# A change to a kernel

A Trainium2 kernel in raw Bass. Each change is traced through the code before it is run; then its result is given, and at the end why.

## The inputs

From the reference program:

~~~python
D_MODEL = 1024
BATCH = 1
SEQ = 512
DEPTH = 1
N_HEADS = 8
HEAD_DIM = 64
ATTN_WIDTH = N_HEADS * HEAD_DIM
KV_RANK = 128
IDX_HEADS = 8
IDX_DIM = 64
TOPK_MAX = 256
Q_BLOCK = 128
CHUNK = 128
GMLP_GROUPS = 4
GMLP_GROUP_DIM = 128
GMLP_WIDTH = GMLP_GROUPS * GMLP_GROUP_DIM
NUM_BUCKETS = 32
MAX_DISTANCE = 128
N_GROUPS = 4
EXPERTS_PER_GROUP = 8
N_EXPERTS = N_GROUPS * EXPERTS_PER_GROUP
TOP_K_INNER = 2
D_FF_EXPERT = 256
EPS = 1e-6
IN_SIZES = (ATTN_WIDTH, KV_RANK, IDX_HEADS * IDX_DIM, IDX_DIM, IDX_HEADS, GMLP_WIDTH, GMLP_WIDTH, D_MODEL, D_MODEL)
IN_COLS = ATTN_WIDTH + KV_RANK + IDX_HEADS * IDX_DIM + IDX_DIM + IDX_HEADS + 2 * GMLP_WIDTH + 2 * D_MODEL
DEPTH_2 = 2
N_HEADS_2 = 16
ATTN_WIDTH_2 = N_HEADS_2 * HEAD_DIM
DILATED_PATTERNS = ((128, 1), (512, 4), (2048, 16))
N_GROUPS_2 = len(DILATED_PATTERNS)
FOX_Q_BLOCK = 128
ROT_DIM = HEAD_DIM // 4
ROPE_THETA = 500000.0
D_FF = -(-8 * D_MODEL // (3 * 256)) * 256
RMS_EPS = 1e-6
NEG_INF = -1e30
def setup_inputs(seed=0):
    out = dict(first_inputs(seed))
    for name, value in second_inputs(seed + 1).items():
        if name != "x":
            out[name + "_2"] = value
    return out
def setup_inputs(seed=0):
    import zlib
    import numpy as np
    out = dict(_drawn_inputs(seed))
    spreads = {}
    factors = {'kv_norm_g': 4.367,
     'ln_v_g': 8.0,
     'ln_v_b': 5.228,
     'b_spatial': 8.0,
     'norm1_g': 3.17,
     'router_expert_b': 2.69,
     'final_norm_g': 4.301,
     'a_norm_2': 8.0,
     'b_norm_2': 6.675,
     'final_norm_2': 7.146,
     'ffn_norm_2': 5.805}
    for name, (base, spread) in spreads.items():
        noise = np.random.default_rng([zlib.crc32(name.encode()), seed]).standard_normal(out[name].shape)
        drawn = base * np.exp(spread * noise) if base else spread * noise
        out[name] = __import__('jax').numpy.asarray(drawn.astype(out[name].dtype))
    for name, factor in factors.items():
        out[name] = (out[name] * factor).astype(out[name].dtype)
    return out
~~~

## The kernel

This version passes the check below. Parts that the changes do not touch are left out, as marked.

~~~python
import concourse.bass as bass
from concourse import mybir
from contextlib import ExitStack
F32 = mybir.dt.float32
F32R = mybir.dt.float32r
I32 = mybir.dt.int32
ALU = mybir.AluOpType
ACT = mybir.ActivationFunctionType
AXX = mybir.AxisListType.X
P = 128
T = 512
NT = T // P
D = 1024
KD = D // P
HALF = 512
HH = 8
DH = 64
NE = 32
NG = 4
# ... lines 20 to 29 left out
R = 64
SLOTS = 50
TRIPS = SLOTS // 2 - 1
# ... lines 33 to 49 left out
B_DIL = 25
# ... lines 51 to 58 left out
QUAD = 4
NORM_IN, NORM_MOE, NORM_A, NORM_F0, NORM_B, NORM_F1 = range(6)
def two_blocks_kernel(nc, a):
    ctx = ExitStack()
    def at(name, kb, shape, dt=F32):
        return nc.alloc_sbuf_tensor_at(name, shape, dt, offset=int((kb + 16) * 1024))
    X = at("X", 1, [P, NT, D])
# ... lines 66 to 75 left out
    gg = small("gg", [P, KD])
    r12 = small("r12", [P, 2, NT])
    rstd2 = small("rstd2", [P, NT])
# ... lines 79 to 85 left out
    rms = small("rms", [P, NT])
    rstd = small("rstd", [P, NT])
    ids = small("ids", [P, 2 * NT], I32)
    gate_w = small("gate_w", [P, 2, NT])
# ... lines 90 to 98 left out
    rsum = small("rsum", [P, 32])
    rinv = small("rinv", [P, 32])
# ... lines 101 to 114 left out
    h_high = at("h_high", 77, [P, KD, T], F32R)
    h_low = at("h_low", 93, [P, KD, T], F32R)
    AR = 109
    xn = at("xn", AR + 80, [P, NT, D])
    band = at("band", AR + 16, [P, HH, BAND])
    qT = at("qT", AR, [P, 4, T])
    qi_first = at("qi_first", AR + 8, [P, 4, T], F32R)
    qi_last = at("qi_last", AR + 36, [P, 4, T], F32R)
    PT = at("PT", AR + 94, [P, 2, T])
# ... lines 124 to 126 left out
    KT = at("KT", AR + 8, [P, 4, T])
    V = at("V", AR + 24, [P, NT, HALF])
# ... lines 129 to 132 left out
    toep = at("toep", AR + 64, [P, HH, T])
# ... lines 134 to 141 left out
    idx_r = at("idx_r", AR + 80, [P, NT, T], F32R)
# ... lines 143 to 149 stand in the diff
    u_high = at("u_high", 9, [P, 4, T], F32R)
    w_uk = at("w_uk_s", 13, [P, HALF])
    w_uv = at("w_uv_s", 15, [P, HALF])
    g_wide = at("g_wide", AR + 72, [P, D])
# ... lines 154 to 190 left out
    xg = at("xg", 29, [R, 2, D])
# ... lines 192 to 196 left out
    het = at("het", AR + 87, [P, 2, R])
    y_out = at("y_out", AR + 88, [R, 2, D])
    y_in = at("y_in", AR, [P, 2, NT, D])
    gw1 = at("gw1", AR + 32, [P, D])
# ... lines 201 to 214 left out
    fqT = [at("fqT0", AR, [P, 2, T]), at("fqT1", AR + 12, [P, 2, T])]
    fkT = [at("fkT0", AR + 4, [P, 2, T]), at("fkT1", AR + 16, [P, 2, T])]
    fV = [at("fV0", AR + 8, [P, NT, QUAD * DH]), at("fV1", AR + 20, [P, NT, QUAD * DH])]
# ... lines 218 to 223 stand in the diff
    fw_split = at("fw_split", AR + 40.5, [P, KD, 32], F32R)
# ... lines 225 to 230 left out
    d_band = nc.dram_tensor("d_band", [HH, P * BAND], F32, kind="Internal").ap()
    d_rows = nc.dram_tensor("d_rows", [2 * T, D], F32, kind="Internal").ap()
# ... lines 233 to 239 stand in the diff
    TB = bank[4:6]
    SB = bank[6:8]
# ... lines 242 to 245 left out
    def sem(name):
        return ctx.enter_context(nc.semaphore(name))
# ... lines 248 to 263 left out
    phase_done = sem("phase_done")
# ... lines 265 to 268 left out
    nm_root = sem("nm_root")
    nm_rows = sem("nm_rows")
    turned = sem("turned")
    turn_high = sem("turn_high")
    turn_free = sem("turn_free")
# ... lines 274 to 301 left out
    at_scores = sem("at_scores")
# ... lines 303 to 312 stand in the diff
    at_done = sem("at_done")
# ... lines 314 to 356 left out
    m_down = sem("m_down")
# ... lines 358 to 363 stand in the diff
    dl_rot = sem("dl_rot")
# ... lines 365 to 404 left out
    tile_loaded = [tile0_loaded, tile1_loaded, tile2_loaded, tile3_loaded]
# ... lines 406 to 415 left out
    GROUP_ORDER = [1, 2, 0]
# ... lines 417 to 433 left out
    PICKS_AFTER = [2, 1, 2, 1, 2, 1, 2, 2, 1, 2] + [1, 1, 2] * 4 + [0, 0] + [1] * 4
    PICKS = [list(range(sum(PICKS_AFTER[:u]), sum(PICKS_AFTER[:u + 1]))) for u in range(33)]
    GATE_STEPS = [2] * 32
    FOX_STEPS = [4] * 8 + [3] * 8
    OUT_STEPS = [3] * 8 + [2] * 8
    GATE_ENDS = [KD * (i + 1) for i in range(8)]
    FOX_ENDS = [KD * (i + 1) for i in range(8)]
    OUT_ENDS = [4 * (i + 1) for i in range(8)] + [32 + 2 * (i + 1) for i in range(8)]
    AO_FILL = [("chunk", c) for c in range(4)] + [("first", h, t) for h in range(2) for t in range(NT)]
    AO_FILL.insert(10, ("tile", 0))
    AO_FILL += [("last", 0, 0), ("tile", 1), ("last", 1, 0), ("last", 0, 1), ("tile", 2), ("last", 1, 1),
                ("last", 0, 2), ("tile", 3), ("last", 1, 2), ("last", 0, 3), ("last", 1, 3)]
    AO_LENGTH = [4 if f[0] in ("first", "last") else 1 for f in AO_FILL]
    AO_ENDS = [sum(AO_LENGTH[:i + 1]) for i in range(len(AO_FILL))]
    AO_STEPS = [0, 0, 2, 2, 4, 4, 4, 4, 4, 4, 4, 5, 5, 5, 4, 4]
    def groups_after(steps, ends):
        done = [sum(steps[:u + 1]) for u in range(len(steps))] + [max(ends)]
        return [[i for i, e in enumerate(ends) if (done[u - 1] if u else 0) < e <= done[u]] for u in range(len(done))]
# ... lines 452 to 455 left out
        return OUT_LAST[g - 16] + (6, 2)
# ... lines 457 to 462 stand in the diff
        return t[:, chunk, tile:T:NT]
    @block.sync
    def _(sp):
# ... lines 466 to 472 left out
        def load_wide(n, w, k0, col):
            dst = shaped(raw, n % 2, 4)
            load(n, n % 2, [(dst[:, 2 * i:2 * i + 2, :],
                             by_k(w)[:, k0 + 2 * i:k0 + 2 * i + 2, col:col + 512]) for i in range(2)])
# ... lines 477 to 525 left out
        for half in range(2):
# ... lines 527 to 583 left out
        sp.dma_start(gw1[:, :], a["final_norm_g"].partition_broadcast(P)).then_inc(gains_loaded, 16)
# ... lines 585 to 589 left out
        next_down(2 * n_less2 + 1, 1)
# ... lines 591 to 602 stand in the diff
# ... lines 603 to 620 left out
        for v in range(6):
            for kind in range(3):
# ... lines 623 to 634 stand in the diff
                    if v % 3 == 2 and kind == 1 and kh == 0:
                        stored_rows(v // 3, 0)
                    if v == 3 and kind == 1 and kh == 0:
                        stored_sums(0)
                        stored_rows(0, 1)
        for half in range(2):
# ... lines 641 to 680 left out
# ... lines 681 to 687 stand in the diff
# ... lines 688 to 693 left out
        for kh in range(2):
# ... lines 695 to 698 left out
        for t in range(NT):
            sp.wait_ge(nm_rows, 7 * NT + t + 1)
# ... lines 701 to 703 left out
    def _(pe):
        def phase_mark():
            pe.drain().then_inc(phase_done, 1)
# ... lines 707 to 727 left out
        def keep_clock(n, place=SB[1], cols=512):
            for _ in range(n):
                pe.matmul(place[:, 0:cols], ident, cst[:, 0:cols], start=True, stop=True)
        chunk = [0]
        def turn(tiles):
            m = chunk[0]
            chunk[0] += 1
            if m >= 2:
                pe.wait_ge(turn_free, m - 1)
            for t, src in enumerate(tiles):
                last = pe.transpose(TB[m % 2][:, t * P:(t + 1) * P], src, ident)
            last.then_inc(turned, 1)
# ... lines 740 to 782 left out
        def tall(n, j0, before=None):
# ... lines 784 to 827 left out
        for kh in range(2):
# ... lines 829 to 840 left out
        unit = 0
# ... lines 842 to 881 left out
        pe.wait_ge(turn_free, chunk[0])
        pe.wait_ge(ix_relu, (NT - 1) * HH)
# ... lines 884 to 890 stand in the diff
                qt, h = divmod(u, heads)
                if u >= deep:
                    pe.wait_ge(at_max, base + u - deep + 2)
                for i in range(2):
                    rows = slice(DH * i, DH * i + DH)
                    pe.matmul(S3[i][:, 0:(qt + 1) * P], q_[rows, h // 2, qt * P:(qt + 1) * P],
                              k_[rows, h // 2, 0:(qt + 1) * P], start=True, stop=False)
                for i in range(2):
# ... lines 899 to 905 stand in the diff
                    last = pe.transpose(T3[u % deep][:, kt * P:(kt + 1) * P],
                                        sc_[:, u % 3, kt * P:(kt + 1) * P], ident)
# ... lines 908 to 930 stand in the diff
                for step in steps[first:first + each[u] + each[u + 1]]:
                    step()
# ... lines 933 to 939 stand in the diff
        pe.wait_ge(masks_made, 1)
        def late_gate(i, k):
# ... lines 942 to 950 left out
            last = pass3(G[2 + i % 2][:, :], (wh[:, k, cc], wl[:, k, cc]),
                         (h_high[:, k, :], h_low[:, k, :]), k == 0, k == KD - 1)
            if k == KD - 1:
                last.then_inc(in_out, 1)
        def picked(qt, h):
# ... lines 956 to 962 stand in the diff
        for b in range(4):
# ... lines 964 to 970 stand in the diff
                elif m == 1:
                    pe.wait_ge(at_done, NT)
                for k in range(4):
                    cc = slice(m * P, (m + 1) * P)
# ... lines 975 to 980 stand in the diff
            for kh in range(2):
                if half == 0:
                    pe.wait_ge(pj_low, 4 * kh + 4)
# ... lines 984 to 988 left out
                by_rows(B_WOUT + 2 * half + kh, 4, (merged_high[kh], merged_low[kh]), 0, 4, G, wait_free, wo_out,
# ... lines 990 to 992 left out
        pe.wait_ge(turn_free, chunk[0])
# ... lines 994 to 1029 left out
        m_gath = [m_gath0, m_gath1]
# ... lines 1031 to 1056 left out
        def down(j, b, uses, come=None):
# ... lines 1058 to 1064 left out
            pe.wait_ge(m_y, j + 1)
            for c in range(2):
# ... lines 1067 to 1074 stand in the diff
            rows_come(b, 1)
# ... lines 1076 to 1088 left out
        pe.wait_ge(m_he, 2 * n_trips)
        pe.matmul(SB[1][0:R, 0:R], ident[:, 0:R], ident[:, 0:R], start=True, stop=True)
# ... lines 1091 to 1098 stand in the diff
        def project(v, i, between=None):
            kind, q = divmod(i, 4)
            pair, kh = slot_parts(v, q)
# ... lines 1102 to 1125 left out
        def project_values(v, first, between=None):
# ... lines 1127 to 1179 left out
        first = chunk[0]
        first_turns(X, lambda n: pe.wait_ge(y_summed, n))
# ... lines 1182 to 1187 stand in the diff
            project(0, i)
        project_values(0, 8)
        unit0 = 32
        for v in range(6):
# ... lines 1192 to 1194 left out
            units = NT * per_tile
# ... lines 1196 to 1216 left out
            def times_values(u):
                t, q = divmod(u, per_tile)
                pe.wait_ge(at_copied, unit0 + u + 1)
                if q == 0:
                    pe.wait_ge(at_done, NT * (v + 1) + t - 1)
                for e in range(hu):
                    h = first_head(q, hu) + 2 * e
                    keys = ([t, t - 1] if t else [0, 0]) if g == 0 else [t]
                    for z, kt in enumerate(keys):
                        o = (e * len(keys) + z) * P
                        last = pe.matmul(G[t % 2][:, h * DH:(h + 1) * DH], dPT[:, u % 3, o:o + P],
                                         dV[:, v % 2, kt, h * DH:(h + 1) * DH], start=(z == 0), stop=(z == len(keys) - 1))
                if q == per_tile - 1:
                    last.then_inc(at_out, 1)
# ... lines 1231 to 1379 left out
        def diagonal(qt, h):
# ... lines 1381 to 1400 left out
        for r in range(4):
            pe.wait_ge(fo_evac, 8 * (r + 1))
            if r < 3:
# ... lines 1404 to 1415 stand in the diff
        for g in range(16, 24):
# ... lines 1417 to 1424 left out
    def _(act):
        def phase_mark():
            act.drain().then_inc(phase_done, 1)
# ... lines 1428 to 1430 left out
        def split_high(n, slot, uses):
            act.wait_ge(raw_loaded[slot], 32 * uses)
            act.activation(w_high[:, slot, :], raw[:, slot, :], ACT.Copy).then_inc(high_done, 1)
# ... lines 1434 to 1440 left out
        def norm_tile(q, t, ready, count):
            act.wait_ge(ready, count)
            act.activation(xn[:, t, :], X[:, t, :], ACT.Square, accum_out=ss[:, t:t + 1]).then_inc(nm_squares, 1)
            act.wait_ge(nm_squares, q + 1)
            act.activation(rms[:, t:t + 1], ss[:, t:t + 1], ACT.Sqrt, bias=eps_col[:, :], scale=1.0 / D)\
               .then_inc(nm_root, 1)
        def second_squares(t):
            act.wait_ge(nm_rows, 2 * NT + t + 1)
            act.activation(y_in[:, 1, t, :], xn[:, t, :], ACT.Square, accum_out=ss[:, t:t + 1]).then_inc(nm_squares, 1)
            act.wait_ge(nm_squares, 3 * NT + t + 1)
            act.activation(rms[:, t:t + 1], ss[:, t:t + 1], ACT.Sqrt, bias=eps_col[:, :], scale=1.0 / D)\
               .then_inc(nm_root, 1)
        def root_table():
            act.activation(eps_root[:, :], eps_col[:, :], ACT.Sqrt)
        chunk = [0]
        def turned_high(dst, scale=None):
            m = chunk[0]
            chunk[0] += 1
            act.wait_ge(turned, m + 1)
            kw = {} if scale is None else {"scale": scale}
            act.activation(dst, TB[m % 2][:, :], ACT.Copy, **kw).then_inc(turn_high, 1)
# ... lines 1462 to 1536 left out
        for m in range(4):
            act.wait_ge(kv_out, m + 1)
            act.activation(KT[:, m, :], G[m][:, :], ACT.Copy).then_inc(kv_copied, 1)
        phase_end(1)
# ... lines 1541 to 1547 stand in the diff
                act.wait_ge(at_turned, base + u + 1)
                act.activation(pt_[:, u % deep, 0:k], T3[u % deep][:, 0:k], ACT.Copy).then_inc(at_copied, 1)
            def unit(u):
                k = (u // heads + 1) * P
                act.wait_ge(at_max, base + u + 1)
                act.activation(sc_[:, u % 3, 0:k], sc_[:, u % 3, 0:k], ACT.Exp, bias=nmx[:, u:u + 1], scale=-1.0,
# ... lines 1554 to 1561 stand in the diff
                    empty(i)
                if u == NT * heads - 1:
# ... lines 1564 to 1571 stand in the diff
        def take_gate(i):
            act.wait_ge(in_out, 28 + i + 1)
            act.activation(gates[:, 8 + i, :], G[2 + i % 2][:, :], ACT.Copy).then_inc(in_evac, 1)
        def gate_blocks(i):
            if i % 2:
                ahead(B_GATES + 4 + i // 2)
            if 2 <= i < 6:
                act.wait_ge(gm_mul, i - 1)
                act.activation(u_high[:, i - 2, :], uT[:, i - 2, :], ACT.Copy).then_inc(gm_high, 1)
# ... lines 1581 to 1589 stand in the diff
            act.wait_ge(pj_sum, c + 1)
            act.activation(merged_high[c // 4][:, c % 4, :], gates[:, c, :], ACT.Copy).then_inc(pj_high, 1)
# ... lines 1592 to 1689 left out
        split_high(B_DIL, B_DIL % 2, B_DIL // 2 + 1)
# ... lines 1691 to 1709 stand in the diff
            pair, kh = slot_parts(v, q)
            for t in (2 * pair, 2 * pair + 1) if kh else ():
# ... lines 1712 to 1716 left out
        def next_block(v, i):
            kind, q = divmod(i, 4)
            pair, kh = slot_parts(v, q)
# ... lines 1720 to 1724 left out
        def after_group(f):
            what = AO_FILL[f]
            if what[0] == "chunk":
                act.wait_ge(ao_out, f + 1)
                act.activation(h_high[:, what[1], :], G[2 + f % 2][:, :], ACT.Copy).then_inc(ao_high, 1)
            elif what[0] == "tile":
                act.wait_ge(ao_out, f + 1)
                act.activation(h_high[:, 4:8, what[1] * P:what[1] * P + P],
                               G[2 + f % 2][:, :].rearrange("p (k n) -> p k n", k=4), ACT.Copy).then_inc(ao_high, 1)
# ... lines 1734 to 1740 stand in the diff
        unit0 = 32
        for v in range(6):
# ... lines 1743 to 1747 left out
            units = NT * per_tile
            def copy(u):
                act.wait_ge(at_turned, unit0 + u + 1)
                act.activation(dPT[:, u % 3, :], TB[u % 2][:, :], ACT.Copy).then_inc(at_copied, 1)
# ... lines 1752 to 1755 left out
            def unit(u):
                act.wait_ge(at_max, unit0 + u + 1)
                for e in range(hu):
                    col = HH * (u // per_tile) + first_head(u % per_tile, hu) + 2 * e
                    last = act.activation(dsc[:, u % 3, e * w:(e + 1) * w], dsc[:, u % 3, e * w:(e + 1) * w],
                                          ACT.Exp, bias=nmx[:, col:col + 1], accum_out=sums[:, col:col + 1])
                last.then_inc(at_prob, 1)
                if g == 0 and u and u % per_tile == 0:
                    merge_weights(u // per_tile - 1)
                if g == 0 and u == units - 1:
                    merge_weights(NT - 1)
# ... lines 1767 to 1802 left out
            norm_tile(NT * 4 + t, t, ao_free, AO_FILL.index(("last", 1, t)) + 1)
# ... lines 1804 to 1850 left out
        def fox_blocks(r, i):
            if i in (1, 3, 7):
                ahead(B_FOX + 3 * r + min(i // 2, 2))
        def out_ahead(g):
# ... lines 1855 to 1861 left out
        act.activation(lgT[:, :], SB[0][0:32, :], ACT.Copy).then_inc(fo_high, 1)
# ... lines 1863 to 1865 left out
        act.activation(fe[:, :, :], fe[:, :, :], ACT.Ln, bias=ones_col[:, :]).then_inc(fo_l, 1)
# ... lines 1867 to 1883 stand in the diff
# ... lines 1884 to 1893 left out
    def _(dve):
        def phase_mark():
            dve.drain().then_inc(phase_done, 1)
# ... lines 1897 to 1899 left out
        steps = [0]
        def step(ins):
            steps[0] += 1
            ins.then_inc(dve_step, 1)
            dve.wait_ge(dve_step, steps[0])
        def mul(out, x, y):
            return dve.tensor_tensor(out=out, in0=x, in1=y, op=ALU.mult)
        def add(out, x, y):
            return dve.tensor_tensor(out=out, in0=x, in1=y, op=ALU.add)
        def sub(out, x, y):
            return dve.tensor_tensor(out=out, in0=x, in1=y, op=ALU.subtract)
        chunk = [0]
        highs = [0]
        def turned_low(dst, high, scale=None):
            m = chunk[0]
            chunk[0] += 1
            highs[0] += 1
            dve.wait_ge(turn_high, highs[0])
            if scale is None:
                last = sub(dst, TB[m % 2][:, :], high.bitcast(F32))
            else:
                last = dve.scalar_tensor_tensor(out=dst, in0=TB[m % 2][:, :], scalar=scale,
                                                in1=high.bitcast(F32), op0=ALU.mult, op1=ALU.subtract)
            last.then_inc(turn_free, 1)
# ... lines 1924 to 1928 left out
        def norm_tile(q, t, dst, wide=None, turned=False):
            dve.wait_ge(nm_root, q + 1)
            step(dve.reciprocal(rstd[:, t:t + 1], rms[:, t:t + 1]))
            if wide is None:
                last = dve.tensor_scalar(dst[:, t, :], X[:, t, :], rstd[:, t:t + 1], None, ALU.mult)
            elif turned:
                last = dve.scalar_tensor_tensor(out=dst[:, t, :].rearrange("p (k q) -> p q k", k=KD),
                                                in0=X[:, t, :].rearrange("p (q k) -> p q k", k=KD),
                                                scalar=rstd[:, t:t + 1],
                                                in1=wide[:, :].rearrange("p (q k) -> p q k", k=KD),
                                                op0=ALU.mult, op1=ALU.mult)
            else:
                last = dve.scalar_tensor_tensor(out=dst[:, t, :], in0=X[:, t, :], scalar=rstd[:, t:t + 1],
                                                in1=wide[:, :], op0=ALU.mult, op1=ALU.mult)
            last.then_inc(nm_rows, 1)
# ... lines 1944 to 2004 left out
        unit = 0
        for qt in range(1, NT):
# ... lines 2007 to 2051 left out
        for g in range(4):
# ... lines 2053 to 2055 left out
            add(sc[:, 0, :].rearrange("p (c i) -> p c i", c=NT), G[g][:, :].rearrange("p (c i) -> p c i", c=NT),
                bs_b[:, g, :].unsqueeze(1).broadcast_to([P, NT, P])).then_inc(gm_free, 1)
# ... lines 2058 to 2065 stand in the diff
                dve.wait_ge(at_scores, base + u + 1)
                if u >= 3:
# ... lines 2068 to 2093 stand in the diff
                pick_eight(2 + i // (TOPK // 8), i % (TOPK // 8))
            else:
# ... lines 2096 to 2106 stand in the diff
            dve.wait_ge(pj_high, c + 1)
            sub(merged_low[c // 4][:, c % 4, :], gates[:, c, :], merged_high[c // 4][:, c % 4, :].bitcast(F32))\
               .then_inc(pj_low, 1)
        for b in range(4):
            if b % 2 == 0:
                dve.wait_ge(late_sigmoid, 1 + b // 2)
            for m in range(4):
                c = 4 * (b // 2) + m
                dve.wait_ge(pj_out, 4 * b + m + 1)
                g = gates[:, KD + c if b % 2 == 0 else c, :]
# ... lines 2117 to 2124 stand in the diff
                merge(c)
# ... lines 2126 to 2172 left out
        groups = logit[:, :, 0:NG]
# ... lines 2174 to 2179 left out
        step(dve.scalar_tensor_tensor(out=el2[:, :, :], in0=oh[:, 0, :, :], scalar=NEG, in1=el[:, :, :],
                                      op0=ALU.mult, op1=ALU.add))
# ... lines 2182 to 2192 left out
        step(dve.scalar_tensor_tensor(out=more[:, :], in0=SB[1][0:NE, 0:steps_of], scalar=1.0 / R,
                                      in1=cst[0:NE, C_SLOT + 1:C_SLOT + T // R], op0=ALU.mult, op1=ALU.is_gt))
# ... lines 2195 to 2212 left out
        step(dve.scalar_tensor_tensor(out=cut7[:, :, :], in0=by_pair(posf).broadcast_to([P, 2 * NT, steps_of]),
                                      scalar=1.0 / R,
                                      in1=cst[:, C_SLOT + 1:C_SLOT + T // R].unsqueeze(1)
                                      .broadcast_to([P, 2 * NT, steps_of]), op0=ALU.mult, op1=ALU.is_ge))
        step(reduce(cut[:, :], cut7[:, :, :], ALU.add))
        step(dve.scalar_tensor_tensor(out=row_of[:, :], in0=cut[:, :], scalar=float(-R), in1=posf[:, :],
                                      op0=ALU.mult, op1=ALU.add))
        step(dve.tensor_tensor(out=row_hot[:, :, :],
                               in0=cst[:, C_SLOT:C_SLOT + R].unsqueeze(1).broadcast_to([P, 2 * NT, R]),
                               in1=by_pair(row_of).broadcast_to([P, 2 * NT, R]), op=ALU.is_equal))
# ... lines 2223 to 2226 left out
        step(dve.scalar_tensor_tensor(out=starts[:, :], in0=G[0][:, NE:2 * NE], scalar=float(NE - 1), in1=slots,
                                      op0=ALU.add, op1=ALU.subtract))
        places(over, starts[:, :])
        step(dve.scalar_tensor_tensor(out=over[:, :], in0=cut[:, :], scalar=1.0, in1=over[:, :],
                                      op0=ALU.min, op1=ALU.mult))
# ... lines 2232 to 2236 left out
        step(dve.tensor_tensor(out=slotf[:, :, :], in0=ends[0:1, :].unsqueeze(1).broadcast_to([1, SLOTS - NE, NE]),
                               in1=cst[0:1, C_SLOT:C_SLOT + SLOTS - NE].unsqueeze(2).broadcast_to([1, SLOTS - NE, NE]),
                               op=ALU.is_le))
# ... lines 2240 to 2253 left out
        m_gath = [m_gath0, m_gath1]
# ... lines 2255 to 2258 left out
        def inner(j, b):
# ... lines 2260 to 2265 left out
            mul(he[:, :], sg[:, :], gated[:, FE:2 * FE]).then_inc(m_he, 1)
# ... lines 2267 to 2269 left out
        def out(j, b, i):
            dve.wait_ge(m_down, j + 1)
# ... lines 2272 to 2278 stand in the diff
                out(j - 2, b, i)
# ... lines 2280 to 2282 left out
        dve.drain().then_inc(m_y, 1)
# ... lines 2284 to 2291 left out
        n_trips = dve.value_load(trips[0:1, 0:1], min_val=NE // 2, max_val=TRIPS)
# ... lines 2293 to 2311 left out
        dve.wait_ge(high_done, B_DIL + 1)
# ... lines 2313 to 2345 stand in the diff
            order = order_of(v)
# ... lines 2347 to 2361 left out
        def after_group(f):
# ... lines 2363 to 2366 left out
            elif what[0] == "tile":
                dve.wait_ge(ao_high, 4 + what[1] + 1)
                part = (slice(0, P), slice(4, 8), slice(what[1] * P, what[1] * P + P))
# ... lines 2370 to 2529 left out
        def add_fox(g):
# ... lines 2531 to 2536 left out
        out_groups = groups_after(OUT_STEPS, OUT_ENDS)
        for r in range(4):
            def decay(t, h, k):
# ... lines 2540 to 2554 stand in the diff
        for g in range(16, 24):
            add_fox(g)
# ... lines 2557 to 2565 left out
    def _(pool):
        def split_low(n, slot):
            pool.wait_ge(high_done, n + 1)
            for q in range(4):
                cols = slice(512 * q, 512 * q + 512)
# ... lines 2571 to 2603 left out
        m_gath = [m_gath0, m_gath1]
# ... lines 2605 to 2628 left out
        def step(j, b):
            pool.wait_ge(m_turned, j + 1)
            gather(j + 2, b, 2 * j + 1)
            pool.wait_ge(m_y, j - 1)
            scatter(j - 3, 1 - b, 2 * j + 2)
# ... lines 2634 to 2636 left out
        n_trips = pool.value_load(trips[0:1, 0:1], min_val=NE // 2, max_val=TRIPS)
# ... lines 2638 to 2734 left out
~~~

## The check

Each version is built for the chip and then run in the instruction-level simulator with its race detector on. The run must end, and the outputs must be finite and agree with the reference within bounds. A version can fail by a data race, a semaphore race, a deadlock, NaN or inf, wrong values, a read of memory that it has not written, or a refusal by the build. The simulator fills memory that was never written with NaN and refuses most reads of bytes that still belong to an earlier tile.

## Change 1, to the kernel above

~~~diff
--- before.py
+++ after.py
@@ -143,7 +143,7 @@
     sc = at("sc", AR + 88, [P, 3, T])
     misc = at("misc", AR + 92, [P, NT, 256])
     ws_t = at("ws_t", AR + 96, [P, 4, P])
-    o_t = at("o_t", 1, [P, 4, T])
+    o_tok = at("o_tok", 1, [P, NT, HALF])
     ckvT = at("ckvT", 9, [P, T])
     ki_high = at("ki_high", 11, [P, T], F32R)
     ki_low = at("ki_low", 1, [P, T], F32R)
@@ -218,6 +218,7 @@
     ncb = [at("ncb0", AR + 24, [P, QUAD, T]), at("ncb1", AR + 32, [P, QUAD, T])]
     o_high = at("o_high", AR + 40, [P, KD, T], F32R)
     o_low = at("o_low", AR + 56, [P, KD, T], F32R)
+    fo_tok = at("fo_tok", AR + 72, [P, NT, QUAD * DH])
     fsc = at("fsc", AR + 76, [P, 3, T])
     fPT = at("fPT", AR + 82, [P, 2, T])
     fw_raw = at("fw_raw", AR + 40, [P, KD, 16])
@@ -233,7 +234,6 @@
     d_y = nc.dram_tensor("d_y", [2 * T, D], F32, kind="Internal").ap()
     d_o = nc.dram_tensor("d_o", [2, T, D], F32, kind="Internal").ap()
     d_c = nc.dram_tensor("d_c", [16, T], F32, kind="Internal").ap()
-    d_r = nc.dram_tensor("d_r", [T], F32, kind="Internal").ap()
     d_ms = nc.dram_tensor("d_ms", [2, 2, 2, T, HH], F32, kind="Internal").ap()
     bank = [ctx.enter_context(nc.psum_tensor(f"bank{i}", [P, 512], F32)) for i in range(8)]
     G = bank[0:4]
@@ -303,10 +303,6 @@
     at_read = sem("at_read")
     at_max = sem("at_max")
     at_prob = sem("at_prob")
-    at_norm = sem("at_norm")
-    at_high = sem("at_high")
-    o_split_high = sem("o_split_high")
-    o_split_low = sem("o_split_low")
     at_turned = sem("at_turned")
     at_copied = sem("at_copied")
     at_out = sem("at_out")
@@ -358,6 +354,7 @@
     m_y = sem("m_y")
     m_idx = sem("m_idx")
     y_summed = sem("y_summed")
+    xg_free = sem("xg_free")
     row_moved = sem("row_moved")
     dl_out = sem("dl_out")
     dl_evac = sem("dl_evac")
@@ -457,6 +454,8 @@
     def ffn_part(r, half, i):
         part = 1 - i if r == 2 and half else i
         return 4 * part, min(4, FF_ROUNDS[r] - 4 * part)
+    R_MOVED = 16 * NT * NT
+    Y_COLS = [slice(0, 256), slice(256, 512), slice(512, D)]
     def tokens(t, chunk, tile, order):
         if order == 0:
             return t[:, chunk, tile * P:(tile + 1) * P]
@@ -591,12 +590,14 @@
         next_up(2 * n_less2 + 3, 1)
         next_down(2 * n_less2 + 2, 0)
         next_down(2 * n_less2 + 3, 1)
+        sp.wait_ge(xg_free, 1)
+        load_wide(B_DIL + 1, a["a_w_in_2"][0], 4, 3 * D * GROUP_ORDER[0])
         sp.wait_ge(phase_done, 3 * 6)
-        for t in range(NT):
+        for piece, cols in enumerate(Y_COLS):
             for k in range(2):
-                r = k * T + t * P
-                sp.dma_start(y_in[:, k, t, :], d_y[r:r + P, :]).then_inc(tile_loaded[t], 16)
-        load_wide(B_DIL + 1, a["a_w_in_2"][0], 4, 3 * D * GROUP_ORDER[0])
+                landed = tile_loaded[k if piece == 0 else piece + 1]
+                sp.dma_start(y_in[:, k, :, cols], d_y[k * T:(k + 1) * T, cols].rearrange("(t p) n -> p t n", p=P))\
+                  .then_inc(landed, 16)
         def dil_block(v, kind, kh):
             load_wide(B_DIL + (v * 3 + kind) * 2 + kh, a["a_w_in_2"][0], 4 * kh,
                       3 * D * group_of(v) + kind * D + HALF * (v // 3))
@@ -623,12 +624,13 @@
                 for kh in range(2):
                     if v or kind:
                         dil_block(v, kind, kh)
-                    if v == 0 and kind == 1 and kh == 0:
+                    if v == 0 and kind == 1 and kh == 1:
                         sp.wait_ge(nm_rows, 4 * NT)
-                        sp.dma_start(d_r.rearrange("(t p) -> p t", p=P), r12[:, 0, :],
-                                     allow_slow_non_contiguous=True).then_inc(row_moved, 16)
-                        sp.wait_ge(row_moved, 16)
-                        sp.dma_start(r12[:, 1, :], d_r.rearrange("(p t) -> p t", t=NT)).then_inc(row_moved, 16)
+                        for tile in range(NT):
+                            quarter = slice(P // NT * tile, P // NT * (tile + 1))
+                            for i in range(NT):
+                                sp.dma_start(r12[quarter, 1, i:i + 1], r12[i:P:NT, 0, tile:tile + 1],
+                                             allow_slow_non_contiguous=True).then_inc(row_moved, 16)
                     if v == 0 and kind == 2 and kh == 0:
                         sp.wait_ge(dl_out, NT)
                         sp.dma_start(X[:, :, :], xn[:, :, :]).then_inc(x_again, 16)
@@ -681,7 +683,7 @@
         fox_load(1, 0)
         sp.wait_ge(fo_row, 1)
         sp.dma_start(d_c, cT[:, :]).then_inc(row_moved, 16)
-        sp.wait_ge(row_moved, 48)
+        sp.wait_ge(row_moved, R_MOVED + 16)
         decay_rows(0)
         decay_rows(1)
         for r in range(1, 4):
@@ -884,7 +886,7 @@
         for t in range(NT):
             pe.matmul((SB + TB)[t][:, :], ckvT[:, t * P:(t + 1) * P], w_uv[:, :], start=True, stop=True)\
               .then_inc(kv_out, 1)
-        def attend(base, norms, tile0, q_, k_, v_, sc_, pt_, mask, steps, each, heads=HH, turns=0):
+        def attend(base, tile0, q_, k_, v_, sc_, pt_, mask, steps, each, heads=HH, turns=0):
             deep = 2
             units = NT * heads
             def scores(u):
@@ -899,7 +901,7 @@
                     cols, adds = mask(qt, h + i)
                     pe.matmul(S3[i][:, cols], ident_r[:, :], adds, start=False, stop=True).then_inc(at_scores, 1)
             def turn_probs(u):
-                pe.wait_ge(at_norm, norms + u + 1)
+                pe.wait_ge(at_prob, base + u + 1)
                 if u >= deep:
                     pe.wait_ge(at_copied, base + u - deep + 1)
                 for kt in range(u // heads + 1):
@@ -908,23 +910,22 @@
                 last.then_inc(at_turned, 1)
             def times_values(u):
                 qt, h = divmod(u, heads)
-                pe.wait_ge(at_copied, base + u + 2)
-                if h == 0 and tile0 + qt >= 2:
+                pe.wait_ge(at_copied, base + u + 1)
+                if h == 0 and qt >= 2:
                     pe.wait_ge(at_done, tile0 + qt - 1)
                 for kt in range(qt + 1):
-                    for i in range(2):
-                        last = pe.matmul(G[qt % 2][DH * i:DH * i + DH, h // 2 * P:(h // 2 + 1) * P],
-                                         v_[:, kt, (h + i) * DH:(h + i + 1) * DH], pt_[:, i, kt * P:(kt + 1) * P],
-                                         start=(kt == 0), stop=(kt == qt))
-                if h == heads - 2:
+                    last = pe.matmul(G[qt % 2][:, h * DH:(h + 1) * DH], pt_[:, u % deep, kt * P:(kt + 1) * P],
+                                     v_[:, kt, h * DH:(h + 1) * DH], start=(kt == 0), stop=(kt == qt))
+                if h == heads - 1:
                     last.then_inc(at_out, 1)
             def pair(u):
-                if u:
-                    times_values(u - 2)
                 turn_probs(u)
+                if u >= 1:
+                    times_values(u - 1)
                 turn_probs(u + 1)
                 if u + deep < units:
                     scores(u + deep)
+                times_values(u)
             scores(0)
             for u in range(0, units, 2):
                 first = sum(each[:u])
@@ -933,7 +934,7 @@
                 if u == 0 and turns:
                     pe.wait_ge(turn_free, turns)
                 pair(u)
-            times_values(units - 2)
+            times_values(units - 1)
             return steps[sum(each):]
         pe.wait_ge(kv_copied, 8)
         pe.wait_ge(turn_free, chunk[0])
@@ -956,7 +957,7 @@
             if h == 0:
                 pe.wait_ge(ix_masked, qt + 1)
             return slice(0, (qt + 1) * P), idx_r[:, qt, 0:(qt + 1) * P]
-        attend(0, 0, 0, qT, KT, V, sc, PT, picked,
+        attend(0, 0, qT, KT, V, sc, PT, picked,
                [lambda i=i, k=k: late_gate(i, k) for i in range(8) for k in range(KD)], GATE_STEPS)
         pe.wait_ge(g_done, 4)
         pe.wait_ge(in_evac, 32)
@@ -964,7 +965,7 @@
             block_ready(B_PROJ + b)
             wh, wl = weights((B_PROJ + b) % 2, 4)
             if b == 1:
-                pe.wait_ge(o_split_low, 4)
+                pe.wait_ge(turn_free, chunk[0])
             for m in range(4):
                 if b:
                     pe.wait_ge(pj_free, 4 * (b - 1) + m + 1)
@@ -975,6 +976,11 @@
                     mov = (u_high[:, k, :], u_low[:, k, :]) if b % 2 == 0 else (h_high[:, k, :], h_low[:, k, :])
                     last = pass3(G[PJ_BANK[b][m]][:, :], (wh[:, k, cc], wl[:, k, cc]), mov, k == 0, k == 3)
                 last.then_inc(pj_out, 1)
+                if b == 0 and m < 2:
+                    pe.wait_ge(at_done, NT)
+                    pe.wait_ge(at_copied, 32)
+                    for c in (2 * m, 2 * m + 1):
+                        turn([o_tok[:, t, c * P:(c + 1) * P] for t in range(NT)])
         phase_mark()
         phase_mark()
         for half in range(2):
@@ -1067,8 +1073,8 @@
                 for half in range(2):
                     if come and c + half == 2:
                         come()
-                    last = pe.matmul(G[2 + half][0:R, :], het[:, c, :], w[:, c, 512 * half:512 * half + 512],
-                                     start=(c == 0), stop=(c == 1))
+                    last = pe.matmul(G[2 + half][R * half:R * half + R, :], het[:, c, :],
+                                     w[:, c, 512 * half:512 * half + 512], start=(c == 0), stop=(c == 1))
             last.then_inc(m_down, 1)
         n_trips = pe.value_load(trips[0:1, 0:1], min_val=NE // 2, max_val=TRIPS)
         for b in range(2):
@@ -1091,8 +1097,8 @@
         turn_he()
         down(2 * n_trips - 1, 1, n_trips)
         phase_mark()
-        keep_clock(16)
-        pe.wait_ge(y_summed, 2)
+        keep_clock(11)
+        pe.wait_ge(y_summed, 1)
         keep_clock(1)
         phase_mark()
         phase_mark()
@@ -1182,6 +1188,8 @@
         for c in range(2, KD + 2):
             pe.wait_ge(turn_free, first + c - 1)
             first_four(c - 2)
+            if c in (2, 4):
+                pe.wait_ge(y_summed, 2 * NT if c == 2 else 3 * NT)
             if c < KD:
                 turn([X[:, t, c * P:(c + 1) * P] for t in range(NT)])
         for i in range(4, 8):
@@ -1404,12 +1412,14 @@
                 steps = [lambda i=i, k=k: project_fox(r + 1, i, k) for i in range(8) for k in range(KD)]
             else:
                 steps = [lambda g=g, i=i: out_fox(g, i) for g in range(16) for i in range(out_group(g)[3])]
-            rest = attend(96 + 16 * r, 32 + 16 * r, 28 + NT * r, fqT[r % 2], fkT[r % 2], fV[r % 2], fsc, fPT, diagonal,
+            rest = attend(96 + 16 * r, 28 + NT * r, fqT[r % 2], fkT[r % 2], fV[r % 2], fsc, fPT, diagonal,
                           steps, FOX_STEPS if r < 3 else OUT_STEPS, QUAD, chunk[0])
             for step in rest[:len(rest) // 2] if r == 3 else rest:
                 step()
             pe.wait_ge(at_done, 28 + NT * (r + 1))
             pe.wait_ge(at_copied, 96 + 16 * (r + 1))
+            for m in range(2):
+                turn([fo_tok[:, t, m * P:(m + 1) * P] for t in range(NT)])
         for step in rest[len(rest) // 2:]:
             step()
         pe.wait_ge(turn_free, chunk[0])
@@ -1541,7 +1551,7 @@
         for t in range(NT):
             act.wait_ge(kv_out, 5 + t)
             act.activation(V[:, t, :], (SB + TB)[t][:, :], ACT.Copy).then_inc(kv_copied, 1)
-        def attend(base, sc_, pt_, groups, empty, blocks, heads=HH, tile_high=None):
+        def attend(base, sc_, pt_, groups, empty, blocks, heads=HH):
             deep = 2
             def copy(u):
                 k = (u // heads + 1) * P
@@ -1554,8 +1564,6 @@
                                accum_out=rsum[:, u:u + 1]).then_inc(at_prob, 1)
                 if u:
                     copy(u - 1)
-                if tile_high and u > heads and u % heads == 1:
-                    tile_high(u // heads - 1)
             for u in range(NT * heads):
                 unit(u)
                 for i in groups[u]:
@@ -1564,8 +1572,6 @@
                     copy(u)
                 for i in groups[u]:
                     blocks(i)
-            if tile_high:
-                tile_high(NT - 1)
             for i in groups[NT * heads]:
                 empty(i)
                 blocks(i)
@@ -1581,9 +1587,8 @@
         attend(0, sc, PT, groups_after(GATE_STEPS, GATE_ENDS), take_gate, gate_blocks)
         act.wait_ge(in_evac, 32)
         act.activation(gates[:, 8:12, :], gates[:, 8:12, :], ACT.Sigmoid).then_inc(late_sigmoid, 1)
-        act.wait_ge(at_done, NT)
         for m in range(4):
-            act.activation(h_high[:, m, :], o_t[:, m, :], ACT.Copy).then_inc(o_split_high, 1)
+            turned_high(h_high[:, m, :])
         act.activation(gates[:, 12:16, :], gates[:, 12:16, :], ACT.Sigmoid).then_inc(late_sigmoid, 1)
         phase_mark()
         def merged(c):
@@ -1691,19 +1696,19 @@
         turned_he(2 * n_less2 + 3)
         root_table()
         phase_mark()
-        for t in range(NT - 1):
-            norm_tile(2 * NT + t, t, y_summed, t + 1)
-        phase_mark()
+        split_high(B_DIL + 1, (B_DIL + 1) % 2, (B_DIL + 1) // 2 + 1)
+        first_after = {2: (0, 1), 3: (2,), 4: (3,)}
+        second_after = {4: (0,), 5: (1, 2), 7: (3,)}
         for c in range(KD):
             turned_high(h_high[:, c, :], gg[:, c:c + 1])
-            if c == 1:
-                norm_tile(2 * NT + NT - 1, NT - 1, y_summed, NT)
-                split_high(B_DIL + 1, (B_DIL + 1) % 2, (B_DIL + 1) // 2 + 1)
-            if 2 <= c < 2 + NT:
-                second_squares(c - 2)
+            for t in first_after.get(c, ()):
+                norm_tile(2 * NT + t, t, y_summed, 2 * NT + t + 1)
+            for t in second_after.get(c, ()):
+                second_squares(t)
             if c == 6:
                 half_read()
                 ahead(B_DIL)
+        phase_mark()
         phase_mark()
         def empty_pair(v, i):
             kind, q = divmod(i, 4)
@@ -1734,7 +1739,7 @@
             elif what[2] == NT - 1:
                 act.wait_ge(ao_out, f + 1)
                 ahead(B_AOUT + (0 if what[0] == "first" else 2) + what[1])
-        act.wait_ge(row_moved, 32)
+        act.wait_ge(row_moved, R_MOVED)
         for i in range(2, 12):
             empty_pair(0, i)
             next_block(0, i)
@@ -1867,17 +1872,14 @@
         for i in range(2, 8):
             empty_fox(0, i)
             fox_blocks(0, i)
-        def fox_high(r, t):
-            act.wait_ge(at_out, 28 + NT * r + t + 1)
-            act.activation(o_high[:, 2 * r:2 * r + 2, t * P:(t + 1) * P],
-                           G[t % 2][:, 0:2 * P].rearrange("p (m q) -> p m q", m=2), ACT.Copy).then_inc(at_high, 1)
         for r in range(4):
             if r < 3:
                 attend(96 + 16 * r, fsc, fPT, groups_after(FOX_STEPS, FOX_ENDS), lambda i: empty_fox(r + 1, i),
-                       lambda i: fox_blocks(r + 1, i), QUAD, lambda t: fox_high(r, t))
+                       lambda i: fox_blocks(r + 1, i), QUAD)
             else:
-                attend(96 + 16 * r, fsc, fPT, groups_after(OUT_STEPS, OUT_ENDS), lambda g: None, out_ahead, QUAD,
-                       lambda t: fox_high(r, t))
+                attend(96 + 16 * r, fsc, fPT, groups_after(OUT_STEPS, OUT_ENDS), lambda g: None, out_ahead, QUAD)
+            for m in range(2):
+                turned_high(o_high[:, 2 * r + m, :])
         phase_mark()
         root_table()
         for t in range(NT):
@@ -2058,8 +2060,14 @@
             dve.wait_ge(gm_free, g + 1)
             mul(uT[:, g, :], sc[:, 0, :], uT[:, g, :]).then_inc(gm_mul, 1)
         dve.wait_ge(gm_mul, 4)
-        def attend(base, tile0, sc_, bias, tile_end, groups=None, between=None, heads=HH):
+        def attend(base, tile0, sc_, bias, out, groups=None, between=None, heads=HH):
             deep = 2
+            def tile_end(t):
+                dve.wait_ge(at_out, tile0 + t + 1)
+                step(dve.reciprocal(rinv[:, heads * t:heads * t + heads], rsum[:, heads * t:heads * t + heads]))
+                mul(out[:, t, :].rearrange("p (h d) -> p h d", h=heads),
+                    G[t % 2][:, 0:heads * DH].rearrange("p (h d) -> p h d", h=heads),
+                    rinv[:, heads * t:heads * t + heads].unsqueeze(2).broadcast_to([P, heads, DH])).then_inc(at_done, 1)
             def unit(u):
                 t, h = divmod(u, heads)
                 k = (t + 1) * P
@@ -2068,26 +2076,15 @@
                     dve.wait_ge(at_turned, base + u - 2)
                 dve.tensor_tensor_reduce(sc_[:, u % 3, 0:k], S3[u % deep][:, 0:k], bias(t, h, k), 1.0, -TAKEN,
                                          ALU.add, ALU.min, nmx[:, u:u + 1]).then_inc(at_max, 1)
-            def normal(u):
-                k = (u // heads + 1) * P
-                dve.wait_ge(at_prob, base + u + 1)
-                step(dve.reciprocal(rinv[:, u:u + 1], rsum[:, u:u + 1]))
-                dve.tensor_scalar(sc_[:, u % 3, 0:k], sc_[:, u % 3, 0:k], rinv[:, u:u + 1], None, ALU.mult)\
-                   .then_inc(at_norm, 1)
-            def beside(u):
+                if h == 1 and t:
+                    tile_end(t - 1)
+            for u in range(NT * heads):
+                unit(u)
                 for i in groups[u] if groups else ():
                     between(i)
-            for u in range(0, NT * heads, 2):
-                unit(u)
-                unit(u + 1)
-                beside(u)
-                normal(u)
-                normal(u + 1)
-                if u and u % heads == 0:
-                    tile_end(u // heads - 1)
-                beside(u + 1)
             tile_end(NT - 1)
-            beside(NT * heads)
+            for i in groups[NT * heads] if groups else ():
+                between(i)
         dve.wait_ge(toep_loaded, 16 * HH)
         def beside(i):
             if i < 2 * TOPK // 8:
@@ -2096,11 +2093,7 @@
                 g = i - 2 * TOPK // 8
                 dve.wait_ge(gm_high, g + 1)
                 sub(u_low[:, g, :], uT[:, g, :], u_high[:, g, :].bitcast(F32)).then_inc(g_done, 1)
-        def tile_out(t):
-            dve.wait_ge(at_out, t + 1)
-            dve.tensor_copy(o_t[:, :, t * P:(t + 1) * P], G[t % 2][:, :].rearrange("p (m q) -> p m q", m=4))\
-               .then_inc(at_done, 1)
-        attend(0, 0, sc, lambda t, h, k: toep[:, h, T - k:T], tile_out, PICKS, beside)
+        attend(0, 0, sc, lambda t, h, k: toep[:, h, T - k:T], o_tok, PICKS, beside)
         def merge(c):
             dve.wait_ge(pj_free, 8 * (c // 4) + 4 + c % 4 + 1)
             add(gates[:, c, :], gates[:, c, :], gates[:, KD + c, :]).then_inc(pj_sum, 1)
@@ -2117,8 +2110,7 @@
                 mul(g, G[PJ_BANK[b][m]][:, :], g).then_inc(pj_free, 1)
                 if b == 0 and m < 2:
                     for i in (2 * m, 2 * m + 1):
-                        dve.wait_ge(o_split_high, i + 1)
-                        sub(h_low[:, i, :], o_t[:, i, :], h_high[:, i, :].bitcast(F32)).then_inc(o_split_low, 1)
+                        turned_low(h_low[:, i, :], h_high[:, i, :])
                 if b % 2 and m:
                     merge(c - 1)
             if b % 2:
@@ -2272,7 +2264,7 @@
             if not isinstance(i, int) or i:
                 dve.wait_ge(m_scat[b], 16 * i)
             dve.tensor_copy(y_out[:, b, 0:512], G[2][0:R, :])
-            dve.tensor_copy(y_out[:, b, 512:1024], G[3][0:R, :]).then_inc(m_y, 1)
+            dve.tensor_copy(y_out[:, b, 512:1024], G[3][R:2 * R, :]).then_inc(m_y, 1)
         def period(j, b, i=None):
             inner(j - 1, 1 - b)
             if i is not None:
@@ -2313,33 +2305,60 @@
         sub(w_low[:, B_DIL % 2, :], raw[:, B_DIL % 2, :], w_high[:, B_DIL % 2, :].bitcast(F32)).then_inc(low_done, 1)
         out(2 * n_less2 + 3, 1, n_less)
         for b in range(2):
+            dve.wait_ge(m_gath[b], 16 * n_trips + 16)
+            last = dve.tensor_copy(xg[:, b, 0:1], G[2][0:R, 0:1])
+        last.then_inc(xg_free, 1)
+        for b in range(2):
             dve.wait_ge(m_scat[b], 16 * n_trips)
             dve.tensor_copy(y_out[:, b, 0:1], G[2][0:R, 0:1])
-            dve.wait_ge(m_gath[b], 16 * n_trips + 16)
-            dve.tensor_copy(xg[:, b, 0:1], G[2][0:R, 0:1])
         phase_mark()
         dve.wait_ge(gains_loaded, 32)
         mul(gg[:, :], gcol[:, NORM_A, :], gcol[:, 6, :])
+        def weighted(k, t, cols):
+            return dve.scalar_tensor_tensor(out=X[:, t, cols], in0=y_in[:, k, t, cols], scalar=gate_w[:, k, t:t + 1],
+                                            in1=X[:, t, cols], op0=ALU.mult, op1=ALU.add)
+        def pair_sum(t, cols):
+            step(weighted(0, t, cols))
+            weighted(1, t, cols).then_inc(y_summed, 1)
+        def dil_low(c):
+            turned_low(h_low[:, c, :], h_high[:, c, :], gg[:, c:c + 1])
+        def first_rows(t):
+            dve.wait_ge(nm_root, 2 * NT + t + 1)
+            step(dve.reciprocal(rstd[:, t:t + 1], rms[:, t:t + 1]))
+            dve.scalar_tensor_tensor(out=xn[:, t, :], in0=X[:, t, :], scalar=rstd[:, t:t + 1], in1=gw1[:, :],
+                                     op0=ALU.mult, op1=ALU.mult).then_inc(nm_rows, 1)
+        dve.wait_ge(tile_loaded[0], 32)
         for t in range(NT):
-            dve.wait_ge(tile_loaded[t], 48)
-            step(dve.scalar_tensor_tensor(out=X[:, t, :], in0=y_in[:, 0, t, :], scalar=gate_w[:, 0, t:t + 1],
-                                          in1=X[:, t, :], op0=ALU.mult, op1=ALU.add))
-            dve.scalar_tensor_tensor(out=X[:, t, :], in0=y_in[:, 1, t, :], scalar=gate_w[:, 1, t:t + 1],
-                                     in1=X[:, t, :], op0=ALU.mult, op1=ALU.add).then_inc(y_summed, 1)
-        phase_mark()
-        dve.wait_ge(y_summed, NT)
-        for c in range(KD):
-            turned_low(h_low[:, c, :], h_high[:, c, :], gg[:, c:c + 1])
-            if 1 <= c <= NT:
-                t = c - 1
-                dve.wait_ge(nm_root, 2 * NT + t + 1)
-                step(dve.reciprocal(rstd[:, t:t + 1], rms[:, t:t + 1]))
-                dve.scalar_tensor_tensor(out=xn[:, t, :], in0=X[:, t, :], scalar=rstd[:, t:t + 1], in1=gw1[:, :],
-                                         op0=ALU.mult, op1=ALU.mult).then_inc(nm_rows, 1)
-            if c == KD - 1:
-                dve.wait_ge(nm_root, 4 * NT)
-                step(dve.reciprocal(rstd2[:, :], rms[:, :]))
-                mul(r12[:, 0, :], rstd[:, :], rstd2[:, :]).then_inc(nm_rows, NT)
+            last = weighted(0, t, Y_COLS[0])
+        step(last)
+        dve.wait_ge(tile_loaded[1], 32)
+        for t in range(NT):
+            weighted(1, t, Y_COLS[0]).then_inc(y_summed, 1)
+        dil_low(0)
+        dil_low(1)
+        dve.wait_ge(tile_loaded[2], 48)
+        for t in range(NT):
+            pair_sum(t, Y_COLS[1])
+        dve.wait_ge(tile_loaded[3], 48)
+        pair_sum(0, Y_COLS[2])
+        pair_sum(1, Y_COLS[2])
+        dil_low(2)
+        pair_sum(2, Y_COLS[2])
+        pair_sum(3, Y_COLS[2])
+        dve.wait_ge(y_summed, 3 * NT)
+        dil_low(3)
+        first_rows(0)
+        dil_low(4)
+        first_rows(1)
+        first_rows(2)
+        dil_low(5)
+        first_rows(3)
+        dil_low(6)
+        dil_low(7)
+        dve.wait_ge(nm_root, 4 * NT)
+        step(dve.reciprocal(rstd2[:, :], rms[:, :]))
+        mul(r12[:, 0, :], rstd[:, :], rstd2[:, :]).then_inc(nm_rows, NT)
+        phase_mark()
         phase_mark()
         stored = [dl_stored0, dl_stored1]
         def rotate(v, kind):
@@ -2540,15 +2559,12 @@
                 if t == 0 and h == 0:
                     dve.wait_ge(fo_ncb[r % 2], 16 * (r // 2 + 1))
                 return ncb[r % 2][:, h, 0:k]
-            def fox_low(t):
-                dve.wait_ge(at_high, NT * r + t + 1)
-                part = (slice(0, P), slice(2 * r, 2 * r + 2), slice(t * P, (t + 1) * P))
-                sub(o_low[part], G[t % 2][:, 0:2 * P].rearrange("p (m q) -> p m q", m=2), o_high[part].bitcast(F32))\
-                   .then_inc(at_done, 1)
             if r < 3:
-                attend(96 + 16 * r, 28 + NT * r, fsc, decay, fox_low, None, None, QUAD)
+                attend(96 + 16 * r, 28 + NT * r, fsc, decay, fo_tok, None, None, QUAD)
             else:
-                attend(96 + 16 * r, 28 + NT * r, fsc, decay, fox_low, out_groups[:-1] + [out_groups[-1][:-2]], add_fox, QUAD)
+                attend(96 + 16 * r, 28 + NT * r, fsc, decay, fo_tok, out_groups[:-1] + [out_groups[-1][:-2]], add_fox, QUAD)
+            for m in range(2):
+                turned_low(o_low[:, 2 * r + m, :], o_high[:, 2 * r + m, :])
         for g in out_groups[-1][-2:]:
             add_fox(g)
         phase_mark()
~~~

### Trace

1. Hunks in order.
 - `o_t` becomes `o_tok` (1, 8 KiB). New `fo_tok` (AR+72, 4 KiB). `d_r` goes.
 - `at_norm`, `at_high`, `o_split_high`, `o_split_low` go; `xg_free` comes.
 - `R_MOVED` = 256; `Y_COLS` cuts D into 256, 256, 512.
 - SP: block 26 is loaded after `xg_free`; `y_in` comes as six column DMAs; `r12` is permuted by 16 SBUF DMAs; the `row_moved` targets change.
 - PE: `attend` writes tokens × head dims; `turn` of `o_tok` and `fo_tok`; `down` puts half 1 on partitions 64:128 of G[3]; `y_summed` waits.
 - ACT: `turned_high` replaces the direct copies; block 26 is split early; norms are interleaved.
 - DVE: `tile_end` normalises; `turned_low`; `xg_free`; piecewise sums.

2. Space. `o_tok` is 4·512·4 = 8192 bytes, as `o_t` was. `fo_tok` is 4·256·4 = 4096 bytes, AR+72 to AR+76, between `o_low` (ends AR+72) and `fsc` (starts AR+76). `g_wide` and `toep` share those bytes in other phases; whether an unprinted fox buffer does is left out.

3. Attention maths. `lhsT = pt_[:, u % deep, kt...]` is keys × queries and `v_` is keys × 64, so the output is queries × 64 at columns h·64. Each head's group closes before the next one's start. The Trainium skill's page on PSUM says a start clears bits, not data, so finished heads in the bank survive. `rsum[:, u]` is per query, and `tile_end` multiplies by `rinv` broadcast over 64 columns: the same normalisation, moved after the product.

4. Is PT overwritten early? The PE order is turn(u), values(u-1), turn(u+1), scores(u+2), values(u). ACT `copy(u)` waits `at_turned` base+u+1. turn(2) follows values(0); turn(3) follows values(1); turn(30) follows values(28). The slot u % 2 has been read each time. T3: turn(u) waits `at_copied` base+u-1, which is copy(u-2). The `sc_` slot u % 3: DVE waits `at_turned` base+u-2, which is turn(u-3). All closed.

5. Does `tile_end` deadlock inside `unit`? At u = 9 DVE waits `at_out` 1, set by values(7) in pair(8) after turn(8). turn(8) needs ACT unit(8), hence DVE unit(8), already issued. copy(7) follows in ACT unit(8). No need of unit(9). For fox, u = 5 needs values(3) in pair(4) likewise. Picks: 16 are done after u = 9 and 32 after u = 21, ahead of the score issues in pair(14) and pair(22). `u_low` at u = 24 to 27 waits `gm_high`, made on ACT by u = 23.

6. Steps ahead of pairs in round 3: out group 2 runs before pair(2) and, with two banks, needs add_fox(0), done at u = 1; group 4 before pair(4) needs add_fox(2) at u = 3; group 9 before pair(12) needs add_fox(7) at u = 11; groups 10 and 11 before pair(14) need 8 and 9 at u = 12 and 13. No cycle.

7. Bank reuse: `if h == 0 and qt >= 2` waits `at_done` tile0+qt-1, which at qt = 2 is tile 0 emptied. For qt = 0, 1 in rounds 1 to 3, PE has waited `at_done` 28+4(r+1)-equivalent at the previous round's end. For the first attention, DVE issues unit(0) only after `gm_mul` 4, so the `at_copied` 1 that PE's values(0) waits for covers G. The last DVE read `tile_end(3)` precedes ACT's next `rsum` writes through `at_max`.

8. Turns of `o_tok`. At b = 0, m = 0 PE signals `pj_out`, waits `at_done` 4 and `at_copied` 32, then turns two chunks; DVE multiplies m = 0 and takes their lows; at m = 1 the next turn needs the first chunk's low. ACT runs four `turned_high` after its first sigmoid. It overwrites `h_high` only after `turned`, behind all late gate matmuls. b = 1 waits `turn_free`. Each engine advances its counter by four, then two per fox round, so parity holds.

9. Could round r read `o_low` too early? In round 3 six steps run before the `turn_free` wait. With ends of 4 steps for eight groups, then 2, and the last groups given `(6, 2)`, the first groups take chunks 0 to 3 (rounds 0, 1), whose lows were waited for at round 2's start. Chunks 4, 5 come from step 32 on. Chunks 6, 7 come after `pe.wait_ge(turn_free, chunk[0])`. In the tail PE turns after half of eight steps; DVE adds two groups, takes the lows, then adds the last two. Closed.

10. `down`: output partitions 64:128, M = 64, column tile 64, a start the Trainium skill's page on TensorE lists. DVE reads `G[3][R:2 * R, :]`, 64 rows, into `y_out` rows 0:64. One input, so the two-SBUF-input hazard does not arise. Reader and writer agree on the rows.

11. `xg_free`. The last gathers into both slots land (`16 * n_trips + 16`), and each was issued after PE's `m_turned`. DVE's dummy writes are then ordered before SP's DMA. The increment also follows the last `out`, which waits the last `m_down`, so PE has finished with the expert weights when ACT splits into `w_high` slot 0. The location of `raw` and the waits in `load` are left out.

12. `y_in`. `tile_loaded[0]` and `[1]` reach 32; `[2]` and `[3]` reach 48 with two DMAs each, and the waits ask for the full totals. `y_summed` is 4, 8, 12 after the pieces. PE waits 8 before chunk 2 (column 256) and 12 before chunk 4 (column 512). ACT's norm of tile t waits 9+t, the moment that tile's last columns land. In piece 0, `step(last)` separates the first in-place writes from the second reads.

13. Interleave of DVE and ACT. low(0), low(1) need turns made on `y_summed` 4. ACT norms 0, 1 after high(2) need 9, 10, done before low(2). PE's 12 needs tiles 2, 3, after low(2), which needs only high(2). ACT norm 3 gives `nm_root` 12 after high(4); second_squares(0) needs `nm_rows` 9, from first_rows(0), before low(4). Tiles 1, 2 need 10, 11, before low(5). Tile 3 needs 12, before low(6). Last, DVE waits `nm_root` 16, after ACT's c = 7. `rms[:, t]` is rewritten only after its reciprocal fed `nm_rows`. No cycle.

14. Phase marks stay three on ACT and DVE here. PE's seventh follows `y_summed` 1, which follows SP's wait for 18, so 18 means six from each.

15. `r12`. Formerly slot [p, 1, i] got token 4p+i. For p = 32·tile+j that is tile `tile`, row 4j+i. `r12[i:P:NT, 0, tile:tile + 1]` gives rows i, i+4, ..., 32 of them, into that quarter. p = 37, i = 2: token 150, tile 1, row 22 = 4·5+2. It agrees. The partition step is in dim 0, as the Trainium skill's page on DMA asks. Sixteen times 16 is 256, waited in full; the `d_c` store comes later, giving 272. The move after block 28 needs, beside its wait for `nm_rows` 4 * NT, block 26 split, done before.

16. Weighing. No fault found. The riskiest access is the early reuse of `xg` and the block 26 slots, closed by `last.then_inc(xg_free, 1)` behind the last `out`. Residual risk is in unprinted buffers near AR+72 and in `load`. The forecast is a pass.

Verdict before the run: it passes the check (chance of passing: 84 in 100).

### Result

The version passed the check. It also gave the right result on a Trainium2 chip.

## Why change 1 passed

A near version failed with a semaphore race:

~~~text
SemaphoreRace: Activation (I-11881) increments semaphore 116:phase_done from 18 to 19 and is not ordered after SP (I-622)'s wait for it >= 18, which can be met by PE (I-3328) (incremented it to 17), DVE (I-14492) (incremented it to 18) and also by DVE (I-14492) (incremented it to 18) and this update: on hardware the wait may pass after either.
~~~

From that version to this one:

~~~diff
--- before.py
+++ after.py
@@ -1698,5 +1698,4 @@
         phase_mark()
         split_high(B_DIL + 1, (B_DIL + 1) % 2, (B_DIL + 1) // 2 + 1)
-        phase_mark()
         first_after = {2: (0, 1), 3: (2,), 4: (3,)}
         second_after = {4: (0,), 5: (1, 2), 7: (3,)}
@@ -1710,4 +1709,5 @@
                 half_read()
                 ahead(B_DIL)
+        phase_mark()
         phase_mark()
         def empty_pair(v, i):
~~~

The place that could break is the early work on block 26 beside SP's `sp.wait_ge(phase_done, 3 * 6)`. That wait means six marks each from PE, ACT and DVE only if nobody's seventh mark can come both before it passes and before another engine's sixth.

In the near version ACT ran `split_high(B_DIL + 1, ...)` and then its seventh `phase_mark()`. The split needs only the load, and SP issues that load after `xg_free` and before its wait for 18. DVE increments `xg_free` before its own sixth mark. ACT's seventh could therefore stand in for a sixth. The message names this: Activation's update from 18 to 19 is not ordered after SP's wait, and either it or PE's update may, together with DVE's, satisfy it.

Here the ACT mark stands after the loop over chunks. `turned_high` waits on `turned`. PE turns only after `y_summed`, which DVE raises after `dve.wait_ge(tile_loaded[0], 32)`. SP issues those `y_in` DMAs after its wait. DVE's seventh mark comes after the same `tile_loaded` wait, and PE's after `pe.wait_ge(y_summed, 1)`. The rule comes from the message; the order comes from the code.

The trace in hindsight. The forecast was right. Step 14 is the one that matters, but its stated reason covers only PE ("PE's seventh follows `y_summed` 1"). It counts ACT's and DVE's marks without placing their sevenths after SP's wait, and ACT's is the one that raced in the near version. Step 16 ranked the reuse of `xg` as riskiest instead. Recounted: `y_summed` 4, 8, 12; `tile_loaded` 32 and 48; `R_MOVED` 256; block 26 in slot 0; eight leftover output steps. Steps 2, 6, 9 and 11 rested partly on left-out lines: the fox buffers, the two-bank assumption, the chunk split in `out_group`, the gather order and `load`. The simulator pass settles the overlap, race and deadlock doubts for the checker; the chip run separately gave the right result.

To carry over. When several engines add to one counting semaphore and a load is moved ahead of a wait on it, check for each engine that its next increment depends on something issued after that wait, or on all the increments that the wait counts, not only that the totals agree.
